# A change to a kernel

A Trainium2 kernel in Tile for eight cores. Each change is traced through the code before it is run; then its result is given, and at the end why.

## The inputs

From the reference program:

~~~python
D_MODEL = 1024
BATCH = 1
SEQ = 2048
DEPTH = 1
W_A = D_MODEL // 2
CONV_A_WIDTH = 31
DIFF_HEAD_DIM = 64
N_DIFF_HEADS = 4
W_B = N_DIFF_HEADS * 2 * DIFF_HEAD_DIM
W_C = D_MODEL // 2
CONV_C_WIDTH = 3
N_BRANCH = 3
Q_BLOCK = 128
NORM_EPS = 1e-6
SUBLN_EPS = 1e-5
SPLIT_SIZES = (W_A, W_A, W_A,
               W_B, W_B, W_B, W_B,
               W_C, W_C, W_C, W_C,
               N_BRANCH * D_MODEL)
N_IN = sum(SPLIT_SIZES)
SPLIT_IDX = tuple(int(i) for i in np.cumsum(SPLIT_SIZES)[:-1])
kernel_name = "hybrid_conformer_diffattn_shortconv_gated"
_drawn_inputs = setup_float32
def setup_float32(seed: int = 0) -> dict:
    key = jax.random.key(0)
    ks = jax.random.split(key, 20)
    f32 = jnp.float32
    nrm = lambda k, shape, scale: jax.random.normal(k, shape, f32) * scale
    return {
        "x": jax.random.normal(ks[0], (BATCH, SEQ, D_MODEL), f32),
        "norm_g": 1.0 + nrm(ks[1], (DEPTH, D_MODEL), 0.05),
        "w_in": nrm(ks[2], (DEPTH, D_MODEL, N_IN), D_MODEL ** -0.5),
        "gate_b": nrm(ks[3], (DEPTH, N_BRANCH * D_MODEL), 0.02),
        "conv_a_w": nrm(ks[4], (DEPTH, CONV_A_WIDTH, W_A), CONV_A_WIDTH ** -0.5),
        "conv_a_b": nrm(ks[5], (DEPTH, W_A), 0.02),
        "ln_a_g": 1.0 + nrm(ks[6], (DEPTH, W_A), 0.05),
        "ln_a_b": nrm(ks[7], (DEPTH, W_A), 0.02),
        "w_a_out": nrm(ks[8], (DEPTH, W_A, D_MODEL), W_A ** -0.5),
        "lam_q1": nrm(ks[9], (DEPTH, DIFF_HEAD_DIM), 0.1),
        "lam_k1": nrm(ks[10], (DEPTH, DIFF_HEAD_DIM), 0.1),
        "lam_q2": nrm(ks[11], (DEPTH, DIFF_HEAD_DIM), 0.1),
        "lam_k2": nrm(ks[12], (DEPTH, DIFF_HEAD_DIM), 0.1),
        "subln_g": 1.0 + nrm(ks[13], (DEPTH, 2 * DIFF_HEAD_DIM), 0.05),
        "w_b_out": nrm(ks[14], (DEPTH, W_B, D_MODEL), W_B ** -0.5),
        "conv_c_w": nrm(ks[15], (DEPTH, CONV_C_WIDTH, W_C), CONV_C_WIDTH ** -0.5),
        "w_c_out": nrm(ks[16], (DEPTH, W_C, D_MODEL), W_C ** -0.5),
        "w_o": nrm(ks[17], (DEPTH, D_MODEL, D_MODEL), D_MODEL ** -0.5),
        "final_g": 1.0 + nrm(ks[18], (D_MODEL,), 0.05),
    }
def setup_float32(seed=0):
    import zlib
    import numpy as np
    out = dict(_drawn_inputs(seed))
    spreads = {}
    factors = {'gate_b': 8.0,
     'conv_a_b': 8.0,
     'ln_a_g': 5.205,
     'ln_a_b': 24.757,
     'lam_q1': 30.025,
     'lam_k1': 44.299,
     'lam_k2': 34.584,
     'subln_g': 4.714,
     'lam_q2': 8.0}
    for name, (base, spread) in spreads.items():
        noise = np.random.default_rng([zlib.crc32(name.encode()), seed]).standard_normal(out[name].shape)
        drawn = base * np.exp(spread * noise) if base else spread * noise
        out[name] = __import__('jax').numpy.asarray(drawn.astype(out[name].dtype))
    for name, factor in factors.items():
        out[name] = (out[name] * factor).astype(out[name].dtype)
    return out
def setup_inputs():
    return {k: jnp.asarray(v).astype(jnp.bfloat16) for k, v in setup_float32(0).items()}
~~~

## The kernel

This version passes the check below.

~~~python
from concourse import mybir
import concourse.bass as bass
from concourse.masks import make_identity
BF = mybir.dt.bfloat16
F32 = mybir.dt.float32
AX = mybir.AxisListType
AF = mybir.ActivationFunctionType
ALU = mybir.AluOpType
NEG = -1.0e30
G = [list(range(8))]
SHARD = ("core_a", "core_b", "hbm")
PE_ = mybir.EngineType.PE
ACT_ = mybir.EngineType.Activation
DVE_ = mybir.EngineType.DVE
DEPTH = 3
FILL = 42
AG_FIRST = True
def input_shard_spec():
    return {
        "x": (None, SHARD, None),
        "conv_a_w": (None, None, SHARD),
    }
def kernel(tc, ins, outs):
    nc = tc.nc
    with (
        tc.sbuf_pool(name="const", bufs=1) as cp,
        tc.sbuf_pool(name="wseg", bufs=8) as wp,
        tc.sbuf_pool(name="tmp", bufs=2) as tp,
        tc.sbuf_pool(name="tmpa", bufs=4) as ta,
        tc.sbuf_pool(name="pexp", bufs=4) as xp,
        tc.psum_pool(name="pmm", bufs=2) as pmm,
        tc.psum_pool(name="ps1", bufs=1) as ps1,
        tc.psum_pool(name="ps2", bufs=2) as ps2,
        tc.psum_pool(name="po", bufs=2) as pop,
        tc.sbuf_pool(name="shared", bufs=1) as sp,
        tc.sbuf_pool(name="evp", bufs=2) as ep,
    ):
        steps = body(tc, nc, ins, outs[0], cp, wp, tp, ta, xp, pmm, ps1, ps2, pop, sp, ep)
        with tc.manual_schedule(engines={PE_, DVE_, ACT_}):
            next(steps)
        with tc.manual_schedule(engines={PE_}):
            env = next(steps)
        with tc.manual_schedule(engines={PE_, DVE_, ACT_}):
            finish_t1(tc, env)
def body(tc, nc, ins, out, cp, wp, tp, ta, xp, pmm, ps1, ps2, pop, sp, ep):
    V, S, P, T = nc.vector, nc.scalar, nc.gpsimd, nc.tensor
    xt = cp.tile([128, 2, 1024], BF, name="xt")
    nc.sync.dma_start(out=xt[:, 0, :], in_=ins["x"][0, 0:128, :])
    ng = cp.tile([128, 8], BF, name="ng")
    nc.scalar.dma_start(out=ng[:], in_=ins["norm_g"].rearrange("o (p k) -> p (o k)", k=8))
    nc.sync.dma_start(out=xt[:, 1, :], in_=ins["x"][0, 128:256, :])
    loads = []
    def after(i, j):
        tc.add_manual_dep(i.ins, j.ins.name, mybir.DependencyInfo(mybir.DependencyClass.Sync, mybir.DependencyReason.DATA), reason="order")
    def load(o, i):
        ld = nc.sync.dma_start(out=o, in_=i).ins
        depth = DEPTH if len(loads) >= 12 else 6
        if len(loads) >= depth:
            tc.add_manual_dep(ld, loads[-depth].name, mybir.DependencyInfo(mybir.DependencyClass.Sync, mybir.DependencyReason.DATA), reason="bounded prefetch")
        loads.append(ld)
    def load_seg(s, n=4):
        w = wp.tile([128, 8, 512], BF, name="wseg")
        src = ins["w_in"][0, :, s * 512:(s + 1) * 512].rearrange("(p k) c -> p k c", k=8)
        for h in range(0, 8, n):
            load(w[:, h:h + n], src[:, h:h + n])
        return w
    def load_out(n):
        w = wp.tile([128, 4, 1024], BF, name="wseg")
        pat = "(b p) d -> p b d" if n == "w_b_out" else "(p b) d -> p b d"
        src = ins[n][0].rearrange(pat, b=4)
        for h in range(2):
            load(w[:, 2 * h:2 * h + 2], src[:, 2 * h:2 * h + 2])
        return w
    segs = {}
    for s in (3, 4, 5, 1, 0):
        segs[s] = load_seg(s, 2 if s == 3 else 4)
    mhalf = cp.tile([128, 1], F32, name="mhalf")
    P.memset(mhalf[:], -0.5)
    half = cp.tile([128, 1], F32, name="half")
    P.memset(half[:], 0.5)
    warm = cp.tile([128, 1], F32, name="warm")
    S.activation(warm[:], mhalf[:], AF.Exp)
    ident = cp.tile([128, 128], BF, name="ident")
    P.memset(ident[:], 0.0)
    identd = P.affine_select(out=ident[:], in_=ident[:], compare_op=ALU.not_equal, fill=1.0, base=0, pattern=[[-1, 128]], channel_multiplier=1)
    QT = cp.tile([65, 2048], BF, name="QT")
    KT = cp.tile([65, 2048], BF, name="KT")
    QT2 = cp.tile([128, 2048], BF, name="QT2")
    KT2 = cp.tile([128, 2048], BF, name="KT2")
    VV = cp.tile([128, 16, 129], BF, name="VV")
    wt = cp.tile([128, 512], BF, name="wt")
    V.memset(wt[:], 0.0)
    V.memset(VV[:, :, 128:129], 1.0)
    after(P.memset(KT[64:65, :], 1.0), identd)
    rx = cp.tile([128, 4, 260], BF, name="rx")
    V.memset(rx[:, :, 0:4], 0.0)
    hr = cp.tile([128, 9, 8], BF, name="hr")
    V.memset(hr[:, 0:1, :], 0.0)
    mcols = []
    for j in range(4):
        mc = cp.tile([128, 65], BF, name=f"mcol{j}")
        V.memset(mc[:], 0.0)
        mcols.append(mc)
    pidv = nc.vector.partition_id()
    def rsq(o, i, pr=slice(0, 128)):
        n = i.shape[1]
        return P.tensor_tensor(out=o[pr], in0=i[pr], in1=mhalf[pr].to_broadcast([pr.stop - pr.start, n]), op=ALU.pow)
    def keep_warm(n):
        wm = ps1.tile([128, 2, 512], F32, name="s1")
        for _ in range(n):
            T.matmul(wm[:, 0, :], ident[:], wt[:], start=True, stop=True)
    keep_warm(4)
    hT = cp.tile([128, 8, 256], BF, name="hT")
    hraw = sp.tile([128, 8, 256], BF, name="hraw", tag="shA")
    junk = sp.tile([128, 2, 1024], BF, name="junk", tag="shB")
    ss = cp.tile([128, 2], F32, name="ss")
    ng32 = cp.tile([128, 8], F32, name="ng32")
    V.tensor_copy(ng32[:], ng[:])
    id32 = cp.tile([128, 128], F32, name="id32")
    V.tensor_copy(id32[:], ident[:])
    pts = {}
    for ks_, pl, nm in (((0,), pop, "o"), ((1,), pop, "o"), ((2, 3), pmm, "mm"), ((4, 5, 6, 7), pmm, "mm")):
        pt = pl.tile([128, len(ks_), 256], BF, name=nm)
        for j, k in enumerate(ks_):
            pts[k] = (pt, j)
    for t in range(2):
        for k in range(8):
            pt, j = pts[k]
            T.transpose(pt[:, j, t * 128:(t + 1) * 128], xt[:, t, k:1024:8], ident[:])
    for k, n in ((0, 1), (1, 1), (2, 2)):
        V.tensor_tensor(out=hraw[:, k:k + n, :], in0=pts[k][0][:], in1=ng[:, k:k + n].unsqueeze(2).to_broadcast([128, n, 256]), op=ALU.mult)
    for k in range(4, 8):
        S.activation(hraw[:, k, :], pts[k][0][:, k - 4, :], AF.Copy, scale=ng32[:, k:k + 1])
    V.scalar_tensor_tensor(out=junk[:, 0, :], in0=xt[:, 0, :], scalar=1.0, in1=xt[:, 0, :], op0=ALU.mult, op1=ALU.mult, accum_out=ss[:, 0:1])
    S.activation(junk[:, 1, :], xt[:, 1, :], AF.Square, accum_out=ss[:, 1:2])
    rs = cp.tile([128, 2], F32, name="rs")
    V.tensor_scalar(out=rs[:], in0=ss[:], scalar1=1.0 / 1024, scalar2=1e-6, op0=ALU.mult, op1=ALU.add)
    rsq(rs, rs)
    def halves(r):
        hl = tp.tile([128, 2, 2], BF, name="hl")
        P.tensor_copy(hl[:, 0, :], r[:])
        P.tensor_tensor(out=hl[:, 1, :], in0=r[:], in1=hl[:, 0, :], op=ALU.subtract)
        rb = tp.tile([128, 2, 2, 128], BF, name="rb")
        for t in range(2):
            P.tensor_copy(rb[:, t], hl[:, :, t].unsqueeze(2).to_broadcast([128, 2, 128]))
        return rb
    def spread(ps, rb):
        for t in range(2):
            for h in range(2):
                T.matmul(ps[:, t * 128:(t + 1) * 128], rb[:, t, h, :], ident[:], start=(h == 0), stop=(h == 1))
    rsb = halves(rs)
    quad = cp.tile([128, 4, 32], F32, name="quad")
    q64 = tp.tile([128, 64], F32, name="q64")
    P.tensor_tensor(out=q64[:], in0=id32[:, 0:64], in1=id32[:, 64:128], op=ALU.add)
    P.tensor_tensor(out=q64[:, 0:32], in0=q64[:, 0:32], in1=q64[:, 32:64], op=ALU.add)
    P.tensor_scalar(out=quad[:], in0=q64[:, 0:32].unsqueeze(1).to_broadcast([128, 4, 32]), scalar1=1.0 / 1024, scalar2=None, op0=ALU.mult)
    twoid = cp.tile([128, 128], BF, name="twoid")
    P.tensor_tensor(out=twoid[:], in0=ident[:], in1=ident[:], op=ALU.add)
    def proj(ps, w, cols, rhs=None):
        for k in range(8):
            T.matmul(ps, w[:, k, cols], hT[:, k, :] if rhs is None else hT[:, k, rhs], start=(k == 0), stop=(k == 7))
    def blk(b):
        return slice(b, 512, 4)
    qs = sp.tile([128, 4, 256], BF, name="qs", tag="shC")
    ks = sp.tile([128, 4, 256], BF, name="ks", tag="shD")
    vs = sp.tile([128, 2, 8, 128], BF, name="vs", tag="shB")
    rsp = ps1.tile([128, 2, 512], F32, name="s1")
    rsf = cp.tile([128, 256], F32, name="rsf")
    for s, dst in ((3, qs), (4, ks)):
        if s == 3:
            pss = [ps2.tile([128, 2, 256], F32, name="s2", tag="s2") for _ in range(2)]
        else:
            pss = [pmm.tile([128, 2, 256], F32, name="mm") for _ in range(2)]
        kss = ((0,), (1,), (2, 3), (4, 5, 6, 7)) if s == 3 else ((0, 1, 2, 3), (4, 5, 6, 7))
        for kk in kss:
            for b in range(4):
                if s == 4 and kk[0] == 0 and b == 2:
                    spread(rsp[:, 0, :], rsb)
                    S.copy(rsf[:], rsp[:, 0, 0:256])
                    for b2 in range(2):
                        V.tensor_tensor(out=qs[:, b2 * 2:b2 * 2 + 2, :], in0=qps[b2][:], in1=rsf[:].unsqueeze(1).to_broadcast([128, 2, 256]), op=ALU.mult)
                    V.tensor_tensor(out=hT[:, 0:4, :], in0=hraw[:, 0:4, :], in1=rsf[:].unsqueeze(1).to_broadcast([128, 4, 256]), op=ALU.mult)
                for k in kk:
                    T.matmul(pss[b // 2][:, b % 2, :], segs[s][:, k, blk(b)], hraw[:, k, :], start=(k == 0 and b % 2 == 0), stop=(k == 7), skip_group_check=True)
        if s == 3:
            qps = pss
            continue
        for b2 in range(2):
            V.tensor_tensor(out=dst[:, b2 * 2:b2 * 2 + 2, :], in0=pss[b2][:], in1=rsf[:].unsqueeze(1).to_broadcast([128, 2, 256]), op=ALU.mult)
        V.tensor_tensor(out=hT[:, 4:8, :], in0=hraw[:, 4:8, :], in1=rsf[:].unsqueeze(1).to_broadcast([128, 4, 256]), op=ALU.mult)
    for t in range(2):
        ps = ps2.tile([128, 512], F32, name="s2", tag="s2")
        for k in range(8):
            T.matmul(ps[:], hraw[:, k, t * 128:(t + 1) * 128], segs[5][:, k, :], start=(k == 0), stop=(k == 7))
        S.activation(vs[:, t, 0:8:2, :], ps[:].rearrange("p (h e) -> p h e", h=4), AF.Copy, scale=rs[:, t:t + 1])
        last_v = V.tensor_copy(vs[:, t, 1:8:2, :], vs[:, t, 0:8:2, :])
    with tc.collective(replica_groups=G, shared_outs=[QT[0:64, :], KT[0:64, :], QT2[64:128, :], KT2[64:128, :], VV[:, :, 0:128]], sems=5) as cc:
        i0 = cc.remote_dma_broadcast_einops(QT[0:64, :].rearrange("p (r t) -> p r t", r=8), qs[:], remote_sem=cc.sems[0], rearrange="R (S c) b t -> S (b c) R t", sizes={"c": 16})
        i3 = cc.remote_dma_broadcast_einops(QT2[64:128, :].rearrange("p (r t) -> p r t", r=8), qs[:], remote_sem=cc.sems[3], rearrange="R (S c) b t -> S (b c) R t", sizes={"c": 16})
        i1 = cc.remote_dma_broadcast_einops(KT[0:64, :].rearrange("p (r t) -> p r t", r=8), ks[:], remote_sem=cc.sems[1], rearrange="R (S c) b t -> S (b c) R t", sizes={"c": 16})
        i4 = cc.remote_dma_broadcast_einops(KT2[64:128, :].rearrange("p (r t) -> p r t", r=8), ks[:], remote_sem=cc.sems[4], rearrange="R (S c) b t -> S (b c) R t", sizes={"c": 16})
        i2 = cc.remote_dma_broadcast_einops(VV[:, :, 0:128], vs[:].rearrange("p t s e -> p t (s e)"), remote_sem=cc.sems[2], rearrange="R p t (S e) -> S p (R t) e")
        cc.wait_inc(cc.sems[0], i0, acquire=[QT[0:64, :]])
        cc.wait_inc(cc.sems[1], i1, acquire=[KT[0:64, :]])
        cc.wait_inc(cc.sems[3], i3, acquire=[QT2[64:128, :]])
        cc.wait_inc(cc.sems[4], i4, acquire=[KT2[64:128, :]])
        cc.wait_inc(cc.sems[2], i2, acquire=[VV[:, :, 0:128]])
    par = cp.tile([128, 48], F32, name="par")
    hgb = cp.tile([128, 24], F32, name="hgb")
    maskq = cp.tile([128, 128], BF, name="maskq")
    P.memset(maskq[:], 0.0)
    P.affine_select(out=maskq[:], in_=maskq[:], compare_op=ALU.is_ge, fill=NEG, base=0, pattern=[[-1, 128]], channel_multiplier=1)
    maskk = cp.tile([128, 128], BF, name="maskk")
    P.memset(maskk[:], 0.0)
    P.affine_select(out=maskk[:], in_=maskk[:], compare_op=ALU.is_ge, fill=NEG, base=0, pattern=[[1, 128]], channel_multiplier=-1)
    onesm = cp.tile([128, 128], BF, name="onesm")
    V.memset(onesm[:], 1.0 / 512.0)
    negid = cp.tile([128, 128], BF, name="negid")
    V.tensor_scalar(out=negid[:], in0=ident[:], scalar1=-1.0, scalar2=None, op0=ALU.mult)
    yield
    for s in (8, 9):
        segs[s] = load_seg(s)
    par16 = cp.tile([128, 48], BF, name="par16")
    lamv = cp.tile([128, 4, 64], BF, name="lamv")
    sg = cp.tile([128, 128], BF, name="sg")
    fg = cp.tile([128, 1024], BF, name="fg")
    nc.sync.dma_start(out=par16[:, 24:28], in_=ins["conv_a_b"].rearrange("o (p b) -> p (o b)", b=4))
    nc.sync.dma_start(out=par16[:, 28:32], in_=ins["ln_a_g"].rearrange("o (p b) -> p (o b)", b=4))
    nc.sync.dma_start(out=par16[:, 32:36], in_=ins["ln_a_b"].rearrange("o (p b) -> p (o b)", b=4))
    nc.sync.dma_start(out=par16[:, 36:48].rearrange("p (k b) -> p k b", b=4), in_=ins["conv_c_w"][0].rearrange("k (p b) -> p k b", b=4))
    nc.sync.dma_start(out=par16[:, 0:24].rearrange("p (i b) -> p i b", b=4), in_=ins["gate_b"][0].rearrange("(i p b) -> p i b", b=4, p=128))
    CB, LG, LB, CW = 24, 28, 32, 36
    u = sp.tile([128, 4, 8, 32], BF, name="u", tag="shE")
    for b2 in range(2):
        pss = [pmm.tile([128, 2, 256], F32, name="mm") for _ in range(2)]
        for x, s in enumerate((1, 0)):
            for b in range(2):
                proj(pss[b][:, x, :], segs[s], blk(b2 * 2 + b))
        for b in range(2):
            ps = pss[b]
            tg = ta.tile([128, 256], F32, name="tga", tag="tA")
            S.activation(tg[:], ps[:, 0, :], AF.Tanh, scale=0.5)
            last_u = V.scalar_tensor_tensor(out=u[:, b2 * 2 + b].rearrange("p j g -> p g j"), in0=tg[:].rearrange("p (g j) -> p g j", j=8), scalar=1.0, in1=ps[:, 1, :].rearrange("p (g j) -> p g j", j=8), op0=ALU.add, op1=ALU.mult)
    with tc.collective(replica_groups=G, shared_outs=[rx[:, b, 4:260] for b in range(4)], sems=4) as cc:
        for b in range(4):
            i0 = cc.remote_dma_broadcast_einops(rx[:, b, 4:260].rearrange("p (r g) -> p r g", r=8), u[:, b], remote_sem=cc.sems[b], rearrange="R (S c) j g -> S (j c) R g", sizes={"c": 16})
        for b in range(4):
            cc.wait_inc(cc.sems[b], i0, acquire=[rx[:, b, 4:260]])
    P.tensor_copy(par[:, 0:36], par16[:, 0:36])
    P.tensor_tensor(out=par[:, 36:48], in0=par16[:, 36:48], in1=half[:].to_broadcast([128, 12]), op=ALU.mult)
    P.tensor_tensor(out=hgb[:], in0=par[:, 0:24], in1=half[:].to_broadcast([128, 24]), op=ALU.mult)
    Wq = cp.tile([128, 40, 4], BF, name="Wq")
    P.memset(Wq[:], 0.0)
    E16 = cp.tile([128, 16], BF, name="E16")
    with nc.allow_low_precision("sum of a 0/1 row with a single 1"):
        V.tensor_reduce(out=E16[:], in_=ident[:].rearrange("p (j c) -> p c j", c=16), axis=AX.X, op=ALU.add)
    V.tensor_scalar(out=E16[:], in0=E16[:], scalar1=0.5, scalar2=None, op0=ALU.mult)
    Tm = cp.tile([128, 4, 5, 8, 16], BF, name="Tm")
    pc = cp.tile([128, 4, 258], BF, name="pc")
    actc = cp.tile([128, 4, 256], BF, name="actc")
    hs = cp.tile([128, 4, 2], BF, name="hs")
    segs[2] = load_seg(2)
    for j in range(8):
        q0 = max(0, 9 - j)
        k0 = q0 + j - 9
        n = min(40 - q0, 31 - k0)
        nc.sync.dma_start(out=Wq[j * 16:(j + 1) * 16, q0:q0 + n, :], in_=ins["conv_a_w"][0, k0:k0 + n, :].rearrange("k (c b) -> c k b", b=4))
    for b in range(4):
        P.tensor_tensor(out=Tm[:, b].rearrange("p m j c -> p j m c"), in0=E16[:].unsqueeze(1).unsqueeze(1).to_broadcast([128, 8, 5, 16]), in1=Wq[:].rearrange("p (m j) b -> p j m b", j=8)[:, ::-1, :, b].unsqueeze(3).to_broadcast([128, 8, 5, 16]), op=ALU.mult)
    for s in (11, 12, 7, 10):
        segs[s] = load_seg(s)
    for j, n in enumerate(("lam_q1", "lam_k1", "lam_q2", "lam_k2")):
        nc.sync.dma_start(out=lamv[:, j, :], in_=ins[n][0, :].partition_broadcast(128))
    nc.sync.dma_start(out=sg[:], in_=ins["subln_g"][0, :].partition_broadcast(128))
    fg2 = cp.tile([128, 256], BF, name="fg2")
    x2 = cp.tile([128, 4, 256], BF, name="x2")
    fgh = cp.tile([128, 256], BF, name="fgh")
    def load_late():
        nc.sync.dma_start(out=fg[:], in_=ins["final_g"][:].partition_broadcast(128))
        for n in range(4):
            nc.sync.dma_start(out=fg2[n * 32:(n + 1) * 32, :], in_=ins["final_g"][n * 256:(n + 1) * 256].partition_broadcast(32))
            nc.sync.dma_start(out=x2[n * 32:(n + 1) * 32], in_=ins["x"][0, 128:256, n * 256:(n + 1) * 256].rearrange("(g p) c -> p g c", g=4))
    scz = cp.tile([128, 4, 256], BF, name="scz")
    saz = cp.tile([128, 4, 8, 32], BF, name="saz")
    tgt = cp.tile([128, 24, 256], BF, name="tgt")
    ysend = sp.tile([128, 4, 8, 32], BF, name="ysend", tag="shD")
    yr = cp.tile([128, 4, 8, 32], BF, name="yr")
    yb = sp.tile([128, 4, 256], BF, name="yb", tag="shC")
    ycen = cp.tile([128, 4, 256], BF, name="ycen")
    ysq = sp.tile([128, 4, 256], BF, name="ysq", tag="shD")
    vln = cp.tile([128, 2], F32, name="vln")
    za = sp.tile([128, 4, 256], BF, name="za", tag="shE")
    tza = sp.tile([128, 4, 256], F32, name="tza", tag="shB")
    acta = cp.tile([128, 4, 256], BF, name="acta")
    mac = cp.tile([128, 8, 256], BF, name="mac")
    sg4 = cp.tile([128, 128], F32, name="sg4")
    gz = cp.tile([128, 2, 512], BF, name="gz")
    actbT = cp.tile([128, 4, 256], BF, name="actbT")
    mT = sp.tile([128, 8, 256], BF, name="mT", tag="shA")
    osend = [cp.tile([128, 8, 128], BF, name=f"osend{t}") for t in range(2)]
    orec = [cp.tile([128, 8, 128], BF, name=f"orec{t}") for t in range(2)]
    nlam = cp.tile([128, 1], F32, name="nlam")
    tail = []
    def mm():
        if tail:
            tail.append(1)
            if len(tail) % 2:
                return ps2.tile([128, 512], F32, name="s2", tag="s2")
        return pmm.tile([128, 512], F32, name="mm", tag="mm")
    def gates(w, s):
        for b2 in range(2):
            ps = pmm.tile([128, 2, 256], F32, name="mm")
            for b in range(2):
                proj(ps[:, b, :], w, blk(b2 * 2 + b))
                if b == 0:
                    yield
            for b in range(2):
                d = s * 4 + b2 * 2 + b
                S.activation(tgt[:, d, :], ps[:, b, :], AF.Tanh, bias=hgb[:, d:d + 1], scale=0.5)
            yield
    def gates_t(w, s, t):
        tok = slice(t * 128, (t + 1) * 128)
        ps = mm()
        for b in range(4):
            proj(ps[:, b * 128:(b + 1) * 128], w, blk(b), tok)
            if b == 1:
                yield
        if t == 1:
            yield
        for b in range(4):
            d = s * 4 + b
            S.activation(tgt[:, d, tok], ps[:, b * 128:(b + 1) * 128], AF.Tanh, bias=hgb[:, d:d + 1], scale=0.5)
        yield
    def gates_h(w, s, t0):
        tok = slice(t0, t0 + 64)
        ps = mm()[:, 0:256].rearrange("p (b t) -> p b t", b=4)
        for b in range(4):
            proj(ps[:, b, :], w, blk(b), tok)
            if b < 2:
                yield
        for b in range(4):
            d = s * 4 + b
            S.activation(tgt[:, d, tok], ps[:, b, :], AF.Tanh, bias=hgb[:, d:d + 1], scale=0.5)
        yield
    def c_out(w, t):
        tok = slice(t * 128, (t + 1) * 128)
        for hf in range(2):
            ps = mm().rearrange("p (b t) -> p b t", b=4) if t else pmm.tile([128, 4, 128], F32, name="mm")
            for b in range(4):
                for k in range(4):
                    T.matmul(ps[:, b, :], w[:, k, hf * 512 + b:hf * 512 + 512:4], actc[:, k, tok], start=(k == 0), stop=(k == 3))
            if t == 1:
                yield
            gd = slice(16 + hf * 4, 20 + hf * 4)
            ci = V.scalar_tensor_tensor(out=mac[:, hf * 4:hf * 4 + 4, tok], in0=tgt[:, gd, tok], scalar=1.0, in1=ps[:], op0=ALU.add, op1=ALU.mult)
            if t == 1:
                after(ci, evac[-1])
            yield
    evac, lexp = [], []
    def b_z(t):
        ps = mm()
        for k in range(8):
            T.matmul(ps[:], hT[:, k, t * 128:(t + 1) * 128], segs[6][:, k, :], start=(k == 0), stop=(k == 7))
            if k == 3:
                yield
        if t == 1:
            yield
        tb = ta.tile([128, 512], F32, name="tb", tag="tA")
        th = S.activation(tb[:], ps[:], AF.Tanh, scale=0.5)
        ts = V.scalar_tensor_tensor(out=tb[:], in0=tb[:], scalar=1.0, in1=ps[:], op0=ALU.add, op1=ALU.mult)
        if t == 1:
            after(th, lexp[-1])
            after(ts, evac[-1])
            evac.append(ts)
        if True:
            P.tensor_tensor(out=gz[:, t, :].rearrange("p (h e) -> p h e", h=4), in0=tb[:].rearrange("p (h e) -> p h e", h=4), in1=sg4[:].unsqueeze(1).to_broadcast([128, 4, 128]), op=ALU.mult)
        yield
    def a_out(t):
        w = segs["wa"]
        av_ = acta[:].rearrange("p b (j g) -> p b j g", g=32)[:, :, :, t * 16:(t + 1) * 16]
        for hf in range(2):
            ps = mm() if hf else ps1.tile([128, 2, 512], F32, name="s1")[:, 0, :]
            for b in range(4):
                for k in range(4):
                    T.matmul(ps[:, b * 128:(b + 1) * 128].rearrange("p (g j) -> p g j", j=8), w[:, k, hf * 512 + b:hf * 512 + 512:4], av_[:, k].rearrange("p j g -> p g j"), start=(k == 0), stop=(k == 3))
            mt = ta.tile([128, 4, 128], BF, name="mt", tag="tA")
            V.scalar_tensor_tensor(out=mt[:], in0=tgt[:, hf * 4:hf * 4 + 4, t * 128:(t + 1) * 128], scalar=1.0, in1=ps[:].rearrange("p (b t) -> p b t", b=4), op0=ALU.add, op1=ALU.mult)
            md = mac[:, hf * 4:hf * 4 + 4, t * 128:(t + 1) * 128]
            V.tensor_tensor(out=md, in0=md, in1=mt[:], op=ALU.add)
            yield
    mth = []
    def c_64(x):
        w, tok = segs["wc"], slice(128 + 64 * x, 192 + 64 * x)
        ps = mm().rearrange("p (b t) -> p b t", b=8)
        for b in range(8):
            for k in range(4):
                T.matmul(ps[:, b, :], w[:, k, b // 4 * 512 + b % 4:b // 4 * 512 + 512:4], actc[:, k, tok], start=(k == 0), stop=(k == 3))
        yield
        after(V.scalar_tensor_tensor(out=mac[:, :, tok], in0=tgt[:, 16:24, tok], scalar=1.0, in1=ps[:], op0=ALU.add, op1=ALU.mult), evac[-1])
        yield
    def a_64(x):
        w, tok = segs["wa"], slice(128 + 64 * x, 192 + 64 * x)
        av_ = acta[:].rearrange("p b (j g) -> p b g j", g=32)[:, :, 16 + 8 * x:24 + 8 * x, :]
        ps = mm().rearrange("p (b t) -> p b t", b=8)
        for b in range(8):
            for k in range(4):
                T.matmul(ps[:, b, :].rearrange("p (g j) -> p g j", j=8), w[:, k, b // 4 * 512 + b % 4:b // 4 * 512 + 512:4], av_[:, k], start=(k == 0), stop=(k == 3))
        yield
        mt = mth[0][:, x].rearrange("p b (c t) -> p (b c) t", t=64)
        V.scalar_tensor_tensor(out=mt, in0=tgt[:, 0:8, tok], scalar=1.0, in1=ps[:], op0=ALU.add, op1=ALU.mult)
        yield
        V.tensor_tensor(out=mac[:, :, tok], in0=mac[:, :, tok], in1=mt, op=ALU.add)
        yield
    def b_out(wb, t0, n, split=False):
        tok = slice(t0, t0 + n)
        m = n // 2 if split else n
        def merge(hf, ps, x):
            tk = slice(t0 + x, t0 + x + m)
            mt = ta.tile([128, 4, m], BF, name="mt", tag="tA")
            V.scalar_tensor_tensor(out=mt[:], in0=tgt[:, 8 + hf * 4:12 + hf * 4, tk], scalar=1.0, in1=ps[:, 0:4 * n].rearrange("p (b t) -> p b t", b=4)[:, :, x:x + m], op0=ALU.add, op1=ALU.mult)
            V.tensor_tensor(out=mT[:, hf * 4:hf * 4 + 4, tk], in0=mac[:, hf * 4:hf * 4 + 4, tk], in1=mt[:], op=ALU.add)
        pss = []
        for hf in range(2):
            ps = pmm.tile([128, 512], F32, name="mm")
            pss.append(ps)
            for b in range(4):
                for k in range(4):
                    T.matmul(ps[:, b * n:(b + 1) * n], wb[:, k, hf * 512 + b:hf * 512 + 512:4], actbT[:, k, tok], start=(k == 0), stop=(k == 3))
            merge(hf, ps, 0)
            if hf and split:
                merge(0, pss[0], m)
                merge(1, pss[1], m)
            yield
    pows = []
    def b_chain(t):
        ov = orec[t][:].rearrange("p (h m) e -> p h m e", m=2)
        av = ta.tile([128, 4, 128], F32, name="av", tag="tA")
        V.scalar_tensor_tensor(out=av[:], in0=ov[:, :, 1, :], scalar=nlam[:], in1=ov[:, :, 0, :], op0=ALU.mult, op1=ALU.add)
        sq = ta.tile([128, 4, 128], F32, name="sq", tag="tA")
        avg = av
        if t == 1:
            avg = ta.tile([128, 4, 128], F32, name="avg", tag="tA")
            gz1 = gz[:, 1, :].rearrange("p (h e) -> p h e", h=4)
            P.tensor_tensor(out=avg[:, 0:2], in0=av[:, 0:2], in1=gz1[:, 0:2], op=ALU.mult)
        sr = tp.tile([128, 4], F32, name="sr")
        for h in range(4):
            if h < 2:
                S.activation(sq[:, h, :], av[:, h, :], AF.Square, scale=2.0 ** -40, accum_out=sr[:, h:h + 1])
            else:
                V.scalar_tensor_tensor(out=sq[:, h, :], in0=av[:, h, :], scalar=2.0 ** -80, in1=av[:, h, :], op0=ALU.mult, op1=ALU.mult, accum_out=sr[:, h:h + 1])
        yield
        sv = tp.tile([128, 4], F32, name="sv")
        V.tensor_scalar(out=sv[:], in0=sr[:], scalar1=1.0 / 128, scalar2=1e-5 * 2.0 ** -80, op0=ALU.mult, op1=ALU.add)
        pows.append(rsq(sv, sv))
        fin_ok = tp.tile([128, 4], F32, name="finok")
        V.tensor_scalar(out=fin_ok[:], in0=sr[:], scalar1=2.0 ** 48, scalar2=2.0 ** -40, op0=ALU.is_lt, op1=ALU.mult)
        if t == 1:
            V.tensor_tensor(out=avg[:, 2:4], in0=av[:, 2:4], in1=gz1[:, 2:4], op=ALU.mult)
        yield
        V.tensor_tensor(out=sv[:], in0=sv[:], in1=fin_ok[:], op=ALU.mult)
        ab = tp.tile([128, 4, 128], BF, name="ab")
        for h in range(4):
            if t == 1 and h % 2:
                S.activation(ab[:, h, :], avg[:, h, :], AF.Copy, scale=sv[:, h:h + 1])
            elif t == 1:
                V.tensor_scalar(out=ab[:, h, :], in0=avg[:, h, :], scalar1=sv[:, h:h + 1], scalar2=None, op0=ALU.mult)
            else:
                V.scalar_tensor_tensor(out=ab[:, h, :], in0=avg[:, h, :], scalar=sv[:, h:h + 1], in1=gz[:, t, h * 128:(h + 1) * 128], op0=ALU.mult, op1=ALU.mult)
        return ab
    def b_transpose(ab, t0, mid=lambda: None):
        pt = ps1.tile([128, 1024], BF, name="s1", tag="s1") if t0 == 0 else pop.tile([128, 512], BF, name="o")
        for h in range(4):
            T.transpose(pt[:, h * 128:(h + 1) * 128], ab[:, h, :], ident[:])
        mid()
        return V.tensor_copy(actbT[:, :, t0:t0 + 128], pt[:, 0:512].rearrange("p (h t) -> p h t", h=4))
    def w_o(wo, t):
        tok = slice(t * 128, (t + 1) * 128)
        y = sp.tile([128, 1024], F32, name="y", tag="shB")
        fs = tp.tile([128, 2], F32, name="fs")
        fin = cp.tile([128, 1024], BF, name=f"fin{t}")
        pss = [mm(), mm()]
        for kh in (0, 4):
            for n in range(2):
                for k in range(kh, kh + 4):
                    T.matmul(pss[n][:], mT[:, k, tok], wo[n][:, k // 4, k % 4, :], start=(k == 0), stop=(k == 7))
                if kh == 4:
                    yn = y[:, n * 512:(n + 1) * 512]
                    V.scalar_tensor_tensor(out=yn, in0=pss[n][:], scalar=0.5, in1=xt[:, t, n * 512:(n + 1) * 512], op0=ALU.mult, op1=ALU.add)
                    S.activation(fin[:, n * 512:(n + 1) * 512], yn, AF.Square, accum_out=fs[:, n:n + 1])
                    if n == 0:
                        P.tensor_tensor(out=yn, in0=yn, in1=fg[:, 0:512], op=ALU.mult)
                yield
        fr = tp.tile([128, 1], F32, name="fr")
        V.tensor_tensor(out=fr[:], in0=fs[:, 0:1], in1=fs[:, 1:2], op=ALU.add)
        ms = V.tensor_scalar(out=fr[:], in0=fr[:], scalar1=1.0 / 1024, scalar2=1e-6, op0=ALU.mult, op1=ALU.add)
        rsq(fr, fr)
        after(V.tensor_tensor(out=y[:, 512:1024], in0=y[:, 512:1024], in1=fg[:, 512:1024], op=ALU.mult), ms)
        V.tensor_scalar(out=fin[:, 0:512], in0=y[:, 0:512], scalar1=fr[:], scalar2=None, op0=ALU.mult)
        fin0.extend((fin, y, fr))
    fin0 = []
    def send0():
        evs = [ep.tile([128, 8, 512], BF, name="ev") for n in range(2)]
        parts = [(evs[0][:, :, 0:256], 0, 256), (evs[0][:, :, 256:512], 256, 512), (evs[1][:], 512, 1024)]
        with tc.collective(replica_groups=G, shared_outs=[orec[1][:]] + [p[0] for p in parts], sems=4) as cc:
            ag = lambda n: cc.remote_dma_broadcast_einops(parts[n][0], fin0[0][:, parts[n][1]:parts[n][2]], remote_sem=cc.sems[n], repeat="R p f -> S p R f")
            if AG_FIRST:
                i0 = ag(0)
            yield
            fin, y, fr = fin0
            after(S.activation(fin[:, 512:1024], y[:, 512:1024], AF.Copy, scale=fr[:]), lexp[-1])
            i1 = cc.remote_dma_broadcast_einops(orec[1][:], osend[1][:], remote_sem=cc.sems[3], rearrange="R p S e -> S p R e")
            if not AG_FIRST:
                i0 = ag(0)
            ag(1)
            ag(2)
            cc.wait_inc(cc.sems[3], i1, acquire=[orec[1][:]])
            yield
            for n in range(3):
                cc.wait_inc(cc.sems[n], i0, acquire=[parts[n][0]])
        for n in range(2):
            nc.sync.dma_start(out=out[0].rearrange("(r t p) d -> p r t d", t=2, p=128)[:, :, 0, n * 512:(n + 1) * 512], in_=evs[n][:])
    fin1 = []
    def w_o32(wo, g):
        tok = slice(128 + 32 * g, 160 + 32 * g)
        ps = ps2.tile([128, 512], F32, name="s2", tag="s2") if g < 2 else pop.tile([128, 512], F32, name="o")
        T.matmul(ps[:, 0:256], twoid[:], x2[:, g, :], start=True, stop=False, skip_group_check=True)
        yield
        for k in range(8):
            for n in range(4):
                T.matmul(ps[n * 32:(n + 1) * 32, 0:256], mT[:, k, tok], wo[n // 2][:, k // 4, k % 4, (n % 2) * 256:(n % 2) * 256 + 256], start=False, stop=(k == 7), skip_group_check=True)
            if k in (3, 5):
                yield
        fs = tp.tile([128, 1], F32, name="fs2")
        fin = cp.tile([128, 256], BF, name=f"fin2{g}")
        yg = ta.tile([128, 256], F32, name="yg", tag="tA")
        S.activation(fin[:], ps[:, 0:256], AF.Square, scale=0.5, accum_out=fs[:])
        yield
        qf = quad[:].rearrange("p n t -> p (n t)")
        T.matmul(ps[:, 256:257], qf, fs[:], start=False, stop=True, skip_group_check=True)
        fr = tp.tile([128, 1], F32, name="fr")
        V.tensor_scalar(out=fr[:], in0=ps[:, 256:257], scalar1=1e-6, scalar2=None, op0=ALU.add)
        rsq(fr, fr)
        V.tensor_tensor(out=yg[:], in0=ps[:, 0:256], in1=fgh[:], op=ALU.mult)
        V.tensor_scalar(out=fin[:], in0=yg[:], scalar1=fr[:], scalar2=None, op0=ALU.mult)
        fin1.append(fin)
    def send1():
        evs = []
        for _ in range(2):
            ev = wp.tile([128, 2, 8, 256], BF, name="wseg")
            evs += [ev[:, 0], ev[:, 1]]
        with tc.collective(replica_groups=G, shared_outs=evs, sems=4) as cc:
            tc.add_manual_dep(cc.barrier_signals[0], pows[1].ins.name, mybir.DependencyInfo(mybir.DependencyClass.Sync, mybir.DependencyReason.DATA), reason="order")
            for g in range(4):
                i0 = cc.remote_dma_broadcast_einops(evs[g], fin1[g][:], remote_sem=cc.sems[g], repeat="R p f -> S p R f")
            for g in range(4):
                cc.wait_inc(cc.sems[g], i0, acquire=[evs[g]])
        for g in range(4):
            for n in range(4):
                nc.sync.dma_start(out=out[0].rearrange("(r t p) d -> p r t d", t=8, p=32)[:, :, 4 + g, n * 256:(n + 1) * 256], in_=evs[g][n * 32:(n + 1) * 32])
    hooks = []
    def filler():
        ccs = []
        for b2 in range(2):
            ps = pmm.tile([128, 2, 256], F32, name="mm")
            for b in range(2):
                proj(ps[:, b, :], segs[8], blk(b2 * 2 + b))
                if b == 0:
                    yield
            cc_ = ta.tile([128, 2, 256], F32, name="ccs", tag="tA")
            S.copy(cc_[:], ps[:])
            ccs.append(cc_)
            yield
        for b2 in range(2):
            ps = pmm.tile([128, 2, 256], F32, name="mm")
            for b in range(2):
                proj(ps[:, b, :], segs[9], blk(b2 * 2 + b))
                if b == 0:
                    yield
            V.tensor_tensor(out=pc[:, b2 * 2:b2 * 2 + 2, 2:258], in0=ccs[b2][:], in1=ps[:], op=ALU.mult)
            yield
        P.tensor_copy(hs[:], pc[:, :, 256:258])
        with tc.collective(replica_groups=G, shared_outs=[hr[:, 1:9, :]], sems=1) as cc:
            i0 = cc.remote_dma_broadcast_einops(hr[:, 1:9, :], hs[:].rearrange("p b t -> p (b t)"), remote_sem=cc.sems[0], repeat="R p f -> S p R f")
            cc.wait_inc(cc.sems[0], i0, acquire=[hr[:, 1:9, :]])
        for b2 in range(2):
            ps = pmm.tile([128, 2, 256], F32, name="mm")
            for b in range(2):
                proj(ps[:, b, :], segs[2], blk(b2 * 2 + b))
                if b == 0:
                    yield
            tz2 = ta.tile([128, 2, 256], F32, name="tz2", tag="tA")
            S.activation(tz2[:], ps[:], AF.Tanh, scale=0.5)
            for b in range(2):
                V.scalar_tensor_tensor(out=saz[:, b2 * 2 + b].rearrange("p j g -> p g j"), in0=tz2[:, b].rearrange("p (g j) -> p g j", j=8), scalar=1.0, in1=ps[:, b].rearrange("p (g j) -> p g j", j=8), op0=ALU.add, op1=ALU.mult)
            yield
        w0, w1 = segs[11], segs[12]
        yield from gates(w0, 0)
        for b2 in range(2):
            ps = pmm.tile([128, 2, 256], F32, name="mm")
            for b in range(2):
                bb = b2 * 2 + b
                for m in range(5):
                    T.matmul(ps[:, b, :], Tm[:, bb, m].rearrange("p j c -> p (j c)"), rx[:, bb, m:m + 256], start=(m == 0), stop=(m == 4))
            S.copy(ysend[:, b2 * 2:b2 * 2 + 2].rearrange("p b r g -> p b (r g)"), ps[:])
            yield
        with tc.collective(replica_groups=G, shared_outs=[yr[:, b] for b in range(4)], sems=4) as cc:
            for b in range(4):
                i0 = cc.remote_dma_broadcast_einops(yr[:, b], ysend[:, b], remote_sem=cc.sems[b], rearrange="R (j c) S g -> S (R c) j g", sizes={"c": 16})
            for b in range(4):
                cc.wait_inc(cc.sems[b], i0, acquire=[yr[:, b]])
        w4 = load_seg(15)
        w5 = load_seg(16)
        hooks.append(V.tensor_copy(pc[:, :, 0:2], hr[:, bass.ds(pidv, 1), :].rearrange("p o (b t) -> p (o b) t", t=2)))
        cvs = {}
        def conv_c(b):
            cv = cvs[b] = ta.tile([128, 256], F32, name="cv", tag="tA")
            P.tensor_scalar(out=cv[:], in0=pc[:, b, 0:256], scalar1=par[:, CW + b:CW + 1 + b], scalar2=None, op0=ALU.mult)
            for k in (1, 2):
                V.scalar_tensor_tensor(out=cv[:], in0=pc[:, b, k:k + 256], scalar=par[:, CW + 4 * k + b:CW + 1 + 4 * k + b], in1=cv[:], op0=ALU.mult, op1=ALU.add)
        it = gates(w1, 1)
        yield next(it)
        conv_c(0)
        yield from it
        for b in range(4):
            cv = cvs[b]
            ps = pmm.tile([128, 2, 256], F32, name="mm")
            proj(ps[:, 0, :], segs[7], blk(b))
            yield
            if b < 3:
                conv_c(b + 1)
            proj(ps[:, 1, :], segs[10], blk(b))
            tz = ta.tile([128, 256], F32, name="tz", tag="tA")
            S.activation(tz[:], ps[:, 1, :], AF.Tanh, scale=0.5)
            V.scalar_tensor_tensor(out=scz[:, b, :], in0=tz[:], scalar=1.0, in1=ps[:, 1, :], op0=ALU.add, op1=ALU.mult)
            last_c = V.tensor_tensor(out=cv[:], in0=cv[:], in1=ps[:, 0, :], op=ALU.mult)
            P.tensor_tensor(out=actc[:, b, :], in0=cv[:], in1=scz[:, b, :], op=ALU.mult)
            yield
        yrf = yr[:].rearrange("p b j g -> p b (j g)")
        lp = cp.tile([128, 2, 64], F32, name="lp")
        lpi = V.tensor_tensor(out=lp[:], in0=lamv[:, 0:4:2, :], in1=lamv[:, 1:4:2, :], op=ALU.mult)
        after(lpi, last_c)
        ls = cp.tile([128, 2], F32, name="ls")
        V.tensor_reduce(out=ls[:], in_=lp[:], axis=AX.X, op=ALU.add)
        le = cp.tile([128, 2], F32, name="le")
        S.activation(le[:], ls[:], AF.Exp)
        V.tensor_tensor(out=nlam[:], in0=le[:, 1:2], in1=le[:, 0:1], op=ALU.subtract)
        V.tensor_scalar(out=nlam[:], in0=nlam[:], scalar1=-0.2, scalar2=None, op0=ALU.add)
        after(V.tensor_scalar(out=sg4[:], in0=sg[:], scalar1=0.4, scalar2=None, op0=ALU.mult), last_c)
        for b in range(4):
            S.activation(yb[:, b, :], yrf[:, b, :], AF.Identity, bias=par[:, CB + b:CB + 1 + b])
        it = gates(w4, 4)
        yield next(it)
        pst = pmm.tile([128, 512], F32, name="mm")
        for b in range(4):
            T.matmul(pst[:, 0:256], onesm[:], yb[:, b, :], start=(b == 0), stop=(b == 3))
        V.tensor_tensor(out=ycen[:], in0=yb[:], in1=pst[:, 0:256].unsqueeze(1).to_broadcast([128, 4, 256]), op=ALU.subtract)
        S.activation(ysq[:], ycen[:], AF.Square)
        yield from it
        it = gates(w5, 5)
        yield next(it)
        pvr = pmm.tile([128, 512], F32, name="mm")
        for t in range(2):
            for b in range(4):
                T.matmul(pvr[:, t:t + 1], ysq[:, b, t * 128:(t + 1) * 128], onesm[:, 0:1], start=(b == 0), stop=(b == 3))
        V.tensor_scalar(out=vln[:], in0=pvr[:, 0:2], scalar1=1e-6, scalar2=None, op0=ALU.add)
        rsq(vln, vln)
        rbs = halves(vln)
        yield next(it)
        yield next(it)
        yield next(it)
        prl = pmm.tile([128, 512], F32, name="mm")
        spread(prl, rbs)
        V.tensor_tensor(out=ycen[:], in0=ycen[:], in1=prl[:, 0:256].unsqueeze(1).to_broadcast([128, 4, 256]), op=ALU.mult)
        for b in range(4):
            S.activation(za[:, b, :], ycen[:, b, :], AF.Identity, bias=par[:, LB + b:LB + 1 + b], scale=par[:, LG + b:LG + 1 + b])
        S.activation(tza[:], za[:], AF.Tanh, scale=0.5)
        V.scalar_tensor_tensor(out=tza[:], in0=tza[:], scalar=1.0, in1=za[:], op0=ALU.add, op1=ALU.mult)
        last_a = V.scalar_tensor_tensor(out=acta[:], in0=tza[:], scalar=0.25, in1=saz[:].rearrange("p b j g -> p b (j g)"), op0=ALU.mult, op1=ALU.mult)
        yield from it
        wc = segs["wc"] = load_out("w_c_out")
        yield from c_out(wc, 0)
        segs[6] = load_seg(6)
        yield from b_z(0)
        segs[13] = load_seg(13)
        segs["wa"] = load_out("w_a_out")
        segs[14] = load_seg(14)
        ch0 = b_chain(0)
        next(ch0)
        next(ch0)
        yield from gates_t(segs[13], 2, 0)
        it = a_out(0)
        yield next(it)
        ab0 = last(ch0)
        yield from it
        segs["wb"] = load_out("w_b_out")
        for n in range(2):
            w = wp.tile([128, 2, 4, 512], BF, name="wseg")
            for hf in range(2):
                load(w[:, hf], ins["w_o"][0, hf * 512:(hf + 1) * 512, n * 512:(n + 1) * 512].rearrange("(p b) c -> p b c", b=4))
            wo.append(w)
        load_late()
        it = gates_t(segs[14], 3, 0)
        yield next(it)
        tr = b_transpose(ab0, 0)
        yield from it
        fgi = P.tensor_tensor(out=fgh[:], in0=fg2[:], in1=half[:].to_broadcast([128, 256]), op=ALU.mult)
        after(fgi, tr)
        yield from b_out(segs["wb"], 0, 128)
        yield from w_o(wo, 0)
        sd = send0()
        next(sd)
        sends.append(sd)
    sends = []
    def last(g):
        try:
            while True:
                next(g)
        except StopIteration as e:
            return e.value
    wo = []
    fl = filler()
    wide = []
    steps, now = [0, 0], [0]
    def fill_even():
        steps[0] += 1
        if now[0] == 3:
            next(fl, None)
            return
        while steps[1] * 50 < steps[0] * FILL:
            next(fl, None)
            steps[1] += 1
    def fill(n=1):
        for _ in range(n):
            next(fl, None)
    chunks = [[0, 2, 4, 6], [8, 10, 12, 14], [1, 3, 5, 7], [9, 11, 13, 15]]
    def pass1(c):
        for j, i in enumerate(chunks[c]):
            ng_ = (i + 8) // 8
            mx = tp.tile([128, 2], F32, name="mx")
            for g in range(ng_):
                t = min(8, i + 1 - 8 * g)
                kb0 = 8 * g
                alone = c == 1 and i < 12 and g == 1
                s1 = ps2.tile([128, 1, 512], F32, name="s2", tag="s2") if alone else ps1.tile([128, 2, 512], F32, name="s1")
                qa = QT[0:64, i * 128:(i + 1) * 128]
                qb = QT2[64:128, i * 128:(i + 1) * 128]
                last = (g == ng_ - 1)
                h = (t + 1) // 2
                dst = mx[:, g:g + 1] if ng_ == 2 else mcols[j][:, 64:65]
                if t == 1 or alone:
                    T.matmul(s1[:, 0, 0:t * 128], qa, KT[0:64, kb0 * 128:(kb0 + t) * 128], start=True, stop=False)
                    T.matmul(s1[:, 0, (t - 1) * 128:t * 128], ident[:], maskq[:], start=False, stop=True)
                    V.tensor_reduce(out=dst, in_=s1[:, 0, 0:t * 128], axis=AX.X, op=ALU.max)
                else:
                    k1 = kb0 + t - h
                    T.matmul(s1[:, 0, 0:h * 128], qa, KT[0:64, kb0 * 128:(kb0 + h) * 128], start=True, stop=True)
                    T.matmul(s1[:, 1, 0:h * 128], qb, KT2[64:128, k1 * 128:(k1 + h) * 128], start=True, stop=not last)
                    if last:
                        T.matmul(s1[:, 1, (h - 1) * 128:h * 128], ident[:], maskq[:], start=False, stop=True)
                    V.tensor_reduce(out=dst, in_=s1[:, :, 0:h * 128], axis=AX.XY, op=ALU.max)
                yield
            if ng_ == 2:
                mr = V.tensor_reduce(out=mcols[j][:, 64:65], in_=mx[:], axis=AX.X, op=ALU.max)
                if hooks:
                    after(mr, hooks.pop())
        yield
        pm = ps1.tile([128, 2, 512], F32, name="s1")[:, 0, :]
        for j in range(4):
            T.matmul(pm[0:65, j * 128:(j + 1) * 128], mcols[j][:], negid[:], start=True, stop=True)
        i = chunks[c][0]
        S.copy(QT[64:65, :].rearrange("p (i t) -> p i t", t=128)[:, i:i + 7:2, :], pm[64:65, :].rearrange("p (i t) -> p i t", t=128))
        yield
    p1s = [pass1(c) for c in range(4)]
    for _ in p1s[0]:
        fill(2)
    for _ in range(4):
        next(p1s[1])
        fill()
    plan = [[1] * 6, [2] * 6 + [3] * 5, [3] * 5, []]
    for c in range(4):
        tiles = chunks[c]
        now[0] = c
        oa = pop.tile([128, 2, 129], F32, name="o")
        ob = pop.tile([128, 2, 129], F32, name="o")
        ot = [oa[:, 0, :], oa[:, 1, :], ob[:, 0, :], ob[:, 1, :]]
        QV = QT[:].rearrange("p (i t) -> p i t", t=128)
        nkb = tiles[3] + 1
        prev = []
        def pv(pe, kb, j0):
            for j in range(j0, 4):
                T.matmul(ot[j], pe[:, j * 128:(j + 1) * 128], VV[:, kb, :], start=(kb == 0 and j % 2 == 0), stop=(kb == tiles[j]), skip_group_check=True)
        done1 = 0
        for kb in range(nkb):
            j0 = sum(1 for i in tiles if i < kb)
            if sends and kb % 2:
                if not wide:
                    wide.append(ps1.tile([128, 2, 512], F32, name="s1"))
                s2 = wide[0][:, kb // 2 % 2, :].rearrange("p (j t) -> p j t", t=128)
            else:
                s2 = ps2.tile([128, 4, 128], F32, name="s2", tag="s2")
            diag = kb == tiles[j0]
            T.matmul(s2[:, j0:4, :], KT[:, kb * 128:(kb + 1) * 128], QV[:, tiles[j0]:tiles[3] + 1:2, :], start=True, stop=not diag)
            if diag:
                T.matmul(s2[:, j0, :], ident[:], maskk[:], start=False, stop=True)
            pe = xp.tile([128, 512], BF, name="pe")
            lexp.append(S.activation(pe[:, j0 * 128:512], s2[:, j0:4, :], AF.Exp, scale=0.125))
            fill_even()
            want = -(-(kb + 1) * len(plan[c]) // nkb)
            while done1 < want:
                next(p1s[plan[c][done1]], None)
                done1 += 1
            prev.append((pe, kb, j0))
            if len(prev) > (3 if sends else 1):
                pv(*prev.pop(0))
        fill_even()
        for p in prev:
            pv(*p)
        if c < 3:
            for _ in p1s[c + 1]:
                pass
        for x, ox in enumerate((oa, ob)):
            rl = tp.tile([128, 2], F32, name="rl")
            V.reciprocal(rl[:], ox[:, :, 128])
            i = tiles[2 * x]
            od = osend[i % 2][:, i // 2:i // 2 + 2, :]
            if x == 0:
                for z in range(2):
                    S.activation(od[:, z, :], ox[:, z, 0:128], AF.Copy, scale=rl[:, z:z + 1])
            else:
                evac.append(V.tensor_tensor(out=od, in0=ox[:, :, 0:128], in1=rl[:].unsqueeze(2).to_broadcast([128, 2, 128]), op=ALU.mult))
        if c == 1:
            t = 0
            with tc.collective(replica_groups=G, shared_outs=[orec[t][:]], sems=1) as cc:
                i0 = cc.remote_dma_broadcast_einops(orec[t][:], osend[t][:], remote_sem=cc.sems[0], rearrange="R p S e -> S p R e")
                cc.wait_inc(cc.sems[0], i0, acquire=[orec[t][:]])
    for _ in fl:
        pass
    sd, = sends
    next(sd)
    mth.append(sp.tile([128, 2, 4, 128], BF, name="mth", tag="shD"))
    tail.append(1)
    yield dict(locals())
def finish_t1(tc, e):
    gates_h, b_chain, b_out, segs = (e[n] for n in ("gates_h", "b_chain", "b_out", "segs"))
    run = lambda g: [None for _ in g]
    ch = b_chain(1)
    (c0, c1), (a0, a1) = ([e[n](x) for x in range(2)] for n in ("c_64", "a_64"))
    (g13, g13b), (g14, g15) = ([gates_h(segs[n], n - 11, t) for t in (128, 192)] for n in (13, 14))
    bz = e["b_z"](1)
    next(bz)
    next(bz)
    next(c0)
    run(bz)
    next(a0)
    run(c0)
    run(g13)
    next(ch)
    next(a0)
    next(ch)
    run(a0)
    next(g14)
    ab1 = e["last"](ch)
    run(g14)
    run(e["sd"])
    e["b_transpose"](ab1, 128)
    wq = [e["w_o32"](e["wo"], g) for g in range(4)]
    b0, bc = (b_out(segs["wb"], t, 64, t == 128) for t in (128, 192))
    next(b0)
    next(wq[0])
    run(b0)
    next(wq[1])
    next(wq[0])
    next(wq[0])
    next(wq[0])
    next(wq[1])
    run(wq[0])
    next(wq[1])
    next(wq[1])
    next(c1)
    run(wq[1])
    run(c1)
    next(a1)
    next(a1)
    run(g13b)
    run(a1)
    run(g15)
    next(bc)
    next(bc)
    next(wq[2])
    next(wq[2])
    next(wq[3])
    next(wq[2])
    next(wq[2])
    next(wq[3])
    run(wq[2])
    run(wq[3])
    e["send1"]()
~~~

## The check

Each version is built for the chip and then run in the instruction-level simulator with its race detector on. The run must end, and the outputs must be finite and agree with the reference within bounds. A version can fail by a data race, a semaphore race, a deadlock, NaN or inf, wrong values, a read of memory that it has not written, or a refusal by the build. The simulator fills memory that was never written with NaN and refuses most reads of bytes that still belong to an earlier tile. Tile gives a tile its slot at its first write; tiles of one tag take their slots in the order in which the code first writes them, while other ready work may be reordered; a deadlock over slots is found when the kernel is built.

## Change 1, to the kernel above

~~~diff
--- before.py
+++ after.py
@@ -401,7 +401,7 @@
     def a_64(x):
         w, tok = segs["wa"], slice(128 + 64 * x, 192 + 64 * x)
         av_ = acta[:].rearrange("p b (j g) -> p b g j", g=32)[:, :, 16 + 8 * x:24 + 8 * x, :]
-        ps = mm().rearrange("p (b t) -> p b t", b=8)
+        ps = (ps1.tile([128, 2, 512], F32, name="s1")[:, 0, :] if x else mm()).rearrange("p (b t) -> p b t", b=8)
         for b in range(8):
             for k in range(4):
                 T.matmul(ps[:, b, :].rearrange("p (g j) -> p g j", j=8), w[:, k, b // 4 * 512 + b % 4:b // 4 * 512 + 512:4], av_[:, k], start=(k == 0), stop=(k == 3))
@@ -486,7 +486,10 @@
                 if kh == 4:
                     yn = y[:, n * 512:(n + 1) * 512]
                     V.scalar_tensor_tensor(out=yn, in0=pss[n][:], scalar=0.5, in1=xt[:, t, n * 512:(n + 1) * 512], op0=ALU.mult, op1=ALU.add)
-                    S.activation(fin[:, n * 512:(n + 1) * 512], yn, AF.Square, accum_out=fs[:, n:n + 1])
+                    if n == 0:
+                        S.activation(fin[:, 0:512], yn, AF.Square, accum_out=fs[:, 0:1])
+                    else:
+                        V.scalar_tensor_tensor(out=fin[:, 512:1024], in0=yn, scalar=1.0, in1=yn, op0=ALU.mult, op1=ALU.mult, accum_out=fs[:, 1:2])
                     if n == 0:
                         P.tensor_tensor(out=yn, in0=yn, in1=fg[:, 0:512], op=ALU.mult)
                 yield
@@ -853,14 +856,17 @@
     run(bz)
     next(a0)
     run(c0)
+    next(ch)
     run(g13)
-    next(ch)
     next(a0)
     next(ch)
+    next(g14)
     run(a0)
-    next(g14)
+    run(g14)
+    next(c1)
+    next(a1)
     ab1 = e["last"](ch)
-    run(g14)
+    run(c1)
     run(e["sd"])
     e["b_transpose"](ab1, 128)
     wq = [e["w_o32"](e["wo"], g) for g in range(4)]
@@ -876,10 +882,7 @@
     run(wq[0])
     next(wq[1])
     next(wq[1])
-    next(c1)
     run(wq[1])
-    run(c1)
-    next(a1)
     next(a1)
     run(g13b)
     run(a1)
~~~

### Trace

1. The diff, by hunk.
   - `a_64`: for x=1, `ps` becomes bank 0 of a two-bank `s1` tile (`ps1`, one slot) instead of an `mm()` tile.
   - `w_o`: the Square of `y[:, 512:1024]` moves from ScalarE to a VectorE `scalar_tensor_tensor` with `accum_out=fs[:, 1:2]`.
   - `finish_t1`, first part: `next(ch)` precedes `run(g13)`; `next(g14)` precedes `run(a0)`; `run(g14)`, `next(c1)`, `next(a1)` precede `last(ch)`; `run(c1)` follows it.
   - `finish_t1`, second part: the old `next(c1)`, `run(c1)` and one `next(a1)` go.

2. Shape of the new `ps`. `[128, 2, 512]` F32 sliced `[:, 0, :]` gives 512 columns; `b=8` leaves 64 columns, and `(g j)` with j=8 gives g=8. `av_` for x=1 takes g 24:32, also 8. One 2 KiB bank holds it all. Eight groups run one after another, each starting at k==0; the Trainium skill says a start clears written-bits and not data, so finished columns survive. The STT reads only bank 0, all of it written.

3. Who holds `s1` when a1 first writes? The last earlier tile is `wide[0]`, read by the odd-kb `AF.Exp` of chunk 3. Those exps come before `finish_t1` and need nothing from it. `b_transpose(ab1, 128)` has t0 != 0 and takes `pop`, so nothing later wants the slot. a1 holding it until `next(a1)` far below blocks nobody.

4. Rotation of `mm()`: `tail` starts with one entry, so the first call yields length 2, `pmm`.
   - Order: bz pmm, c0 ps2, a0 pmm, g13 ps2, g14 pmm, c1 ps2, g13b pmm, g15 ps2. Dropping a1 swaps the last two pools.
   - ps2, two slots: c0, g13, c1, wq0, wq1, g15. c1 needs c0's STT (`run(c0)`, earlier). wq0 needs g13's tanh (earlier). wq1 needs c1's STT, issued by `run(c1)` before any wq starts. g15 needs wq0's readers, ended by `run(wq[0])`.
   - pmm: bz, a0, g14, b0 hf0, b0 hf1, g13b, bc hf0, bc hf1. g14 needs bz's tanh and STT, done in `run(bz)`. b0 needs a0's `mt` STT (second `next(a0)`) and g14's tanh. g13b needs b0's merges; bc needs the other b0 bank and g13b's tanh. Every releaser is earlier in the manual order.

5. Can the three fixed queues close a cycle?
   - VectorE: c0 STT, `av`, the h=2,3 squares, a0 `mt`, `sv`, `avg[2:4]`, a0 add, `ab`, c1 STT. ScalarE: h=0,1 squares, g13 tanh, g14 tanh, `ab` copies.
   - `av` waits for `orec[1]`; its send is issued by `next(sd)` at the end of `body`, before all this on every core. g13's tanh may stall behind the squares, and those read only `av`. No wait points at a later PE instruction.

6. Tag `tA`, four slots: `tb`, `av`, `sq`, `avg`, then the merges' `mt`. a_64 writes `mth`, not `tA`, and gates_h takes none, so moving `next(ch)` leaves the order intact. `avg[:, 0:2]` on GpSimd follows the `gz` product from `run(bz)`.

7. Data order in `mac`. c1's STT writes tokens 192:256; a1's add comes later, in `run(a1)`; bc reads after both. Tokens 128:192 get c0's STT and a0's add before b0. `mth[0][:, 1]` is written by the remaining first `next(a1)` after the matmuls, and read by the add. Counting a1: matmuls, STT, then `run` adds; no step is lost. c1: matmuls, then `run` gives the STT.

8. Earlier last reads of `wc` and `wa` only free `wseg` slots sooner for `send1`; `pows[1]` is appended by the second `next(ch)`, long before `send1`.

9. `w_o` square: is the operand set legal? SBUF F32 in, bf16 out, F32 accumulator, both inputs the same view, hence the same starting quadrant. It parallels `junk` with `accum_out=ss[:, 0:1]`. Value: y*y summed, as Square did. `fr` reads both `fs` columns after both writers; `y[:, 512:1024] * fg` is a write after the read of `yn`, which Tile tracks. `fin[:, 512:1024]` scratch is overwritten by send0's Copy; that write-after-write across engines is ordered by Tile, since it tracks both writes of `fin`. `ag(1)`, `ag(2)` come after that Copy.

10. Weighing: no fault stands. The riskiest new access is a1's write to `s1`, closed by `wide[0]`'s readers, `lexp.append(S.activation(...))`, all being earlier; next is wq1's ps2 slot, closed by `run(c1)`. The forecast is a pass.

Verdict before the run: it passes the check (chance of passing: 90 in 100).

### Result

The version passed the check.

## Why change 1 passed

A near version deadlocked:

~~~text
concourse.bass_interp.DeadlockException: Deadlock detected!
Tile mm_2141 (needed by I-2142, InstMatmult from kernel.py::428) is waiting for a slot of tag 'mm' (without tag= or offset=, a tile's tag is its name) of pool 'pmm' (bufs=2); all of that tag's slots are held by mm_2068, mm_2119.
If the tiles on a line above must be live at the same time, raise bufs= for their tag or give some of them another tag.
Core 0, ins I-2143, InstMatmult from kernel.py::428 deadlocked waiting for instruction I-2142, InstMatmult from kernel.py::428 to start in instruction I-2143
[cut]
~~~

From that version to this one:

~~~diff
--- before.py
+++ after.py
@@ -402,5 +402,5 @@
         w, tok = segs["wa"], slice(128 + 64 * x, 192 + 64 * x)
         av_ = acta[:].rearrange("p b (j g) -> p b g j", g=32)[:, :, 16 + 8 * x:24 + 8 * x, :]
-        ps = mm().rearrange("p (b t) -> p b t", b=8)
+        ps = (ps1.tile([128, 2, 512], F32, name="s1")[:, 0, :] if x else mm()).rearrange("p (b t) -> p b t", b=8)
         for b in range(8):
             for k in range(4):
~~~

The place most likely to break is the two `pmm` slots under `b_out`. For tokens 128:192 it is called with `split` true, so `merge(0, pss[0], m)` runs only after the second half's matmuls. Both `mm` banks are therefore live at once and need both slots.

This change moves the first `next(a1)` ahead of `b0`, while a1's bank is read only by the next `next(a1)`, after `run(b0)`. Had a1 drawn from `mm()`, the alternation by `len(tail)` would have given it `pmm`: bz pmm, c0 ps2, a0 pmm, g13 ps2, g14 pmm, c1 ps2, a1 pmm. Three tiles would then want two slots. VectorE, also in manual order, could not reach the `scalar_tensor_tensor` that frees a1's bank, because it stands behind b0's merges, and those need the waiting matmul.

The near version does that, and differs only in the `ps =` line of `a_64`. Its message has mm_2141 waiting while mm_2068 and mm_2119 hold both slots. Counted from the hunk header, kernel.py::428 is the `T.matmul` of `b_out`, so mm_2141 is a bank of `b_out`; by the code order it is b0's second half, and a1 (mm_2068) and b0's first half (mm_2119) are the holders. The rule, that a tile waits until a slot of its tag is free, is in the message.

Here `ps1.tile([128, 2, 512], F32, name="s1")` takes a1 out of `pmm`. No later code writes an `s1` tile, so holding that slot blocks nothing.

On a chip. No chip run of this version is shown, and a pass in the simulator leaves that open.

The trace in hindsight. The forecast was right. Steps 3 and 4 decided it: the `s1` slot has no later taker, and the remaining `pmm` list of bz, a0, g14, the two b0 halves, g13b and the two bc halves has every releaser earlier. Step 4 did not say that the split keeps both b0 banks live together, which is why a1 could not stay in `mm`; its conclusion stands without it.

Step 6's list for `tA` is wrong in two details: `avg` is first written before `sq`, and the `yg` of `w_o32` takes that tag too. The diff changes neither order, so the step's conclusion stands. 

Step 3's placing of `wide[0]` in chunk 3 rests on a filler count the trace did not make; any such reader precedes `finish_t1` all the same. The pass settles the open doubt on slot order when the kernel is built, and the one on the VectorE square in the simulator only.

To carry over. When a reorder in a manually scheduled kernel starts a PSUM tile earlier but leaves its reader late, count the tiles of that tag live in between, including a split routine that holds two banks at once, against the pool's bufs.
